# A change to a kernel

A Trainium2 kernel in raw Bass. Each change is traced through the code before it is run; then its result is given, and at the end why.

## The inputs

From the reference program:

~~~python
D_MODEL = 1024
BATCH = 1
SEQ = 256
DEPTH = 4
N_MIXERS = 3
N_MLA_LAYERS = (DEPTH + 2) // 3
N_SWA_LAYERS = (DEPTH + 1) // 3
N_FOX_LAYERS = DEPTH // 3
BLOCK = 128
NEG_INF = -1e30
RMS_EPS = 1e-6
LN_EPS = 1e-5
DEEPNORM_ALPHA = (2 * DEPTH) ** 0.25
DEEPNORM_BETA = (8 * DEPTH) ** -0.25
MLA_HEADS = 16
MLA_NOPE_DIM = 64
MLA_ROPE_DIM = 32
MLA_V_DIM = 64
MLA_Q_RANK = 384
MLA_KV_RANK = 256
ROPE_THETA = 10000.0
MLA_WIDTH = MLA_HEADS * MLA_V_DIM
MLA_IN = MLA_Q_RANK + MLA_KV_RANK + MLA_ROPE_DIM + MLA_WIDTH
SWA_Q_HEADS = 16
SWA_KV_HEADS = 4
SWA_GROUP = SWA_Q_HEADS // SWA_KV_HEADS
SWA_HEAD_DIM = 64
WINDOW = 128
SWA_WIDTH = SWA_Q_HEADS * SWA_HEAD_DIM
SWA_KV_WIDTH = SWA_KV_HEADS * SWA_HEAD_DIM
SWA_IN = 2 * SWA_WIDTH + 2 * SWA_KV_WIDTH
FOX_HEADS = 16
FOX_HEAD_DIM = 64
FOX_WIDTH = FOX_HEADS * FOX_HEAD_DIM
FOX_IN = 4 * FOX_WIDTH + FOX_HEADS
DEPTH_2 = 1
POOL_WINDOWS = (2, 4, 8, 16)
POOL_GROUPS = len(POOL_WINDOWS)
POOL_WIDTH = D_MODEL // 2
EPS = 1e-6
def setup_inputs(seed=0):
    out = dict(first_inputs(seed))
    for name, value in second_inputs(seed + 1).items():
        if name != "x":
            out[name + "_2"] = value
    return out
def setup_inputs(seed=0):
    import zlib
    import numpy as np
    out = dict(_drawn_inputs(seed))
    spreads = {}
    factors = {'mla_q_norm': 8.0,
     'mla_kv_norm': 8.0,
     'swa_sinks': 8.0,
     'b_ada_2': 4.449,
     'norm_mix_g_2': 8.0,
     'pool_scale_2': 3.227,
     'norm_ffn_g_2': 23.878,
     'norm_final_g_2': 7.813}
    for name, (base, spread) in spreads.items():
        noise = np.random.default_rng([zlib.crc32(name.encode()), seed]).standard_normal(out[name].shape)
        drawn = base * np.exp(spread * noise) if base else spread * noise
        out[name] = jnp.asarray(drawn.astype(out[name].dtype))
    for name, factor in factors.items():
        out[name] = (out[name] * factor).astype(out[name].dtype)
    return out
~~~

## The kernel

This version passes the check below. Parts that the changes do not touch are left out, as marked.

~~~python
import concourse.bass as bass
import numpy as np
from concourse import mybir
from contextlib import ExitStack
F32 = mybir.dt.float32
F32R = mybir.dt.float32r
U32 = mybir.dt.uint32
BF16 = mybir.dt.bfloat16
ALU = mybir.AluOpType
ACT = mybir.ActivationFunctionType
AX = mybir.AxisListType
P = 128
S = 256
B = S // P
D = 1024
KD = D // P
DEPTH = 4
# ... lines 18 to 21 left out
HEADS = 16
HD = 64
Q_RANK, KV_RANK, ROPE = 384, 256, 32
MLA_DK = HD + ROPE
MLA_IN = Q_RANK + KV_RANK + ROPE + D
LATENT = Q_RANK + KV_RANK
MLA_GATE = LATENT + ROPE
SWA_KV = 4
SWA_GROUP = HEADS // SWA_KV
WINDOW = 128
MOBA_HEADS = 8
AW = MOBA_HEADS * HD
# ... lines 34 to 36 left out
PEER_HEADS = 8
GT = 4
NKEYS = 128
TOPK = 16
HK = PEER_HEADS * TOPK
COLS = 512
CK = 4
# ... lines 44 to 50 left out
ADA_UNITS = 6 * D // COLS // DEPTH
# ... lines 52 to 96 left out
class Unit:
    def __init__(self, plan, kind, dst, how, ktiles=KD, cols=COLS, pieces=0, k0=0, col0=0, tiles=4, width=P, pair=None):
        self.kind, self.dst, self.how = kind, dst, how
        self.ktiles, self.cols, self.pieces, self.k0, self.col0 = ktiles, cols, pieces, k0, col0
        self.tiles, self.width = tiles, width
        self.n = len(plan)
        self.pair = self.n % PAIRS if pair is None else pair
        same = [u for u in plan if u.pair == self.pair]
        self.before = same[-1] if same else None
        last = plan[-1].count if plan else {"act": 0, "dve": 0}
        self.count = dict(last)
        self.pieces_done = (plan[-1].pieces_done if plan else 0) + pieces
# ... lines 109 to 121 left out
def build(nc, x_in, stream, table_in, bands_in, ln_in, mla_norm_in, sinks_in, wf_in, bf_in, c_in, bada_in, g2_in,
          pool_w_in, pool_scale_in, aug_in, keys_in, x_spill, mod_rows, out):
    n_chunks = stream.shape[0]
    with ExitStack() as ctx:
        def sb(name, shape, dt=F32):
            return ctx.enter_context(nc.sbuf_tensor(name, shape, dt))
        def sem(name):
            return ctx.enter_context(nc.semaphore(name))
# ... lines 130 to 150 left out
        c_col = sb("c_col", [P, KD])
        bf = sb("bf", [HEADS, 1])
        banks = ctx.enter_context(nc.psum_tensor("banks", [P, 8, COLS], F32))
# ... lines 154 to 174 left out
        mla = dict(h=cut(0, B, MLA_IN), q=cut(3392, B, HEADS * MLA_DK), kv=cut(6464, B, HEADS * 2 * HD),
                   k=cut(10560, B, HEADS * MLA_DK), qT=cut(13632, HEADS, S), kT=cut(17728, HEADS, S),
                   o=cut(10560, B, D), tmp=cut(27200, 4, HEADS, 16), g=cut(28224, LATENT))
        attn = dict(qT=cut(0, KD, S), kT=cut(2048, KD, S), v=cut(4096, B, D), gate=cut(6144, B, D),
                    o=cut(8192, B, D), aug=cut(13056, 2, S))
        aug = cut(13568, 2, S)
        forget = cut(10240, 3, S)[0:HEADS]
        ada_sum = [cut(21824, COLS), cut(32256, COLS), cut(26624, COLS)]
        moba = dict(mod=cut(0, 6, D), h=cut(6144, B, D), u=cut(8192, B, AW), q=cut(9216, B, AW), k=cut(10240, B, AW),
# ... lines 184 to 187 left out
        peer = dict(h=cut(6144, B, D), qT=cut(8192, 2 * PEER_HEADS, S), keys=cut(12288, 2 * PEER_HEADS * NKEYS),
                    scores=cut(28672, B, 2 * PEER_HEADS, NKEYS), pick=cut(22528, B, 3, HK),
# ... lines 190 to 206 left out
        def turn_units(dstT, tiles, width=P, how=COPY2, t_at=0):
            found = []
            for t0 in range(0, tiles, 4):
                n = min(4, tiles - t0)
                cuts = [(t_at + t0, t_at + t0 + min(n, 2))] + ([(t_at + t0 + 2, t_at + t0 + n)] if n > 2 else [])
                dst = [cut if dstT is None else dstT[0:width, cut[0]:cut[1]] for cut in cuts]
                found.append(Unit(plan, "turn", dst, how[:len(dst)], col0=t0, tiles=n, width=width))
            return found
        def split_turn_units(tiles, t_at=0):
            return turn_units(None, tiles, how=SPLIT2, t_at=t_at)
        def token_units(dst, width, how=COPY2, pieces=4, **k):
            return [Unit(plan, "token", [dst[:, b, c:min(c + COLS, width)] for b in range(B)], how,
                         cols=min(COLS, width - c), pieces=pieces, **k) for c in range(0, width, COLS)]
# ... lines 220 to 231 left out
        layers = []
        for l in range(DEPTH):
            kind = ("mla", "swa", "fox")[l % 3]
            L = dict(kind=kind, l=l)
            L["xT"] = split_turn_units(KD)
            if kind == "mla":
                L["w_in"] = token_units(mla["h"], MLA_IN)
                L["cT"] = split_turn_units(5)
# ... lines 240 to 252 stand in the diff
                L["f"] = [Unit(plan, "own", [forget[:, 0]], [("dve", "add_bias")])]
# ... lines 254 to 261 stand in the diff
        M = dict(kind="moba", l=DEPTH)
        M["hT"] = split_turn_units(KD)
        M["u"] = token_units(moba["u"], AW)
        M["q"] = token_units(moba["q"], AW)
        M["k"] = token_units(moba["k"], AW)
        M["v"] = token_units(moba["v"], AW)
        M["gates"] = token_units(moba["gates"], 2 * D, SIGM2)
        M["diffT"] = [Unit(plan, "own", [moba["diffT"][:, 0:2], moba["diffT"][:, 2:4]], COPY2)]
# ... lines 270 to 290 left out
        piece_landed = [sem(f"piece_landed{s}") for s in range(RAW * CK // PK)]
# ... lines 292 to 297 left out
        squares_ready, latent_ready, gate_silu = sem("squares_ready"), sem("latent_ready"), sem("gate_silu")
        q_roped, k_roped, k_built = sem("q_roped"), sem("k_roped"), sem("k_built")
        queries_turned = sem("queries_turned")
        scores_full, scores_taken, max_ready = sem("scores_full"), sem("scores_taken"), sem("max_ready")
        probs_ready, probsT_full, probsT_ready = sem("probs_ready"), sem("probsT_full"), sem("probsT_ready")
        out_full, out_taken = sem("out_full"), sem("out_taken")
        f_abs, f_exp, aug_ready = sem("f_abs"), sem("f_exp"), sem("aug_ready")
# ... lines 305 to 316 left out
        def wait_full(eng, unit):
            if unit.pieces:
                eng.wait_ge(piece_used, unit.pieces_done)
            else:
                eng.wait_ge(unit_full, unit.fulls)
        def wait_put(eng, units):
            for e in ("act", "dve"):
                counts = [part[e] for u in units for part in u.part_count if e in part]
                if counts:
                    eng.wait_ge(evac_sem[e], max(counts))
# ... lines 327 to 329 left out
        ADA_CHUNKS = ADA_UNITS * KD // CK
# ... lines 331 to 334 left out
        HALF = NKEYS // 2
        @block.sync
        def _(sp):
# ... lines 338 to 340 left out
            for L in layers:
# ... lines 342 to 347 left out
                for use, n in order:
                    for half in range(2):
# ... lines 350 to 352 left out
                        sp.dma_start(half_raw(s), stream[n][:, half * PIECE:(half + 1) * PIECE]).then_inc(piece_landed[s], 16)
# ... lines 354 to 361 left out
            with sp.Fori(at // RAW, n_chunks // RAW) as turn:
                for s in range(RAW):
                    for half in range(2):
                        sp.wait_ge(piece_lo, 2 * RAW * turn - 2 * RAW + 2 * s + half + 1 - 2 * DEPTH * ADA_CHUNKS)
                        sp.dma_start(half_raw(2 * s + half), stream[RAW * turn + s][:, half * PIECE:(half + 1) * PIECE]).then_inc(
# ... lines 367 to 372 left out
        def _(pool):
# ... lines 374 to 379 left out
            def rotate_queries(b):
# ... lines 381 to 389 left out
                pool.tensor_tensor(tmp[3], x1, sin, ALU.mult).then_inc(queries_turned, 1)
# ... lines 391 to 401 left out
            for l in range(DEPTH):
                for i in range(ADA_UNITS):
                    n = ADA_UNITS * l + i
                    if l:
                        pool.wait_ge(mod_stored, 16 * ADA_UNITS * l)
# ... lines 407 to 409 left out
                if layers[l]["kind"] == "mla":
                    pool.wait_ge(tables_loaded, 16)
                    pool.wait_ge(k_roped, l // 3 + 1)
                    wait_put(pool, layers[l]["q_up"])
# ... lines 414 to 422 left out
                for i in range(ADA_UNITS):
                    n = ADA_UNITS * l + i
                    wait_put(pool, [layers[l]["ada"][i // 2]])
# ... lines 426 to 435 left out
            pool.wait_ge(mod_stored, 16 * DEPTH * ADA_UNITS)
# ... lines 437 to 449 left out
        def _(pe):
# ... lines 451 to 458 left out
            def drop_piece(mm):
                piece[0] += 1
                mm.then_inc(piece_used, 1)
# ... lines 462 to 465 left out
            def project(unit, late=()):
                bank_free(unit)
                two = [bank_of(unit, 0), bank_of(unit, 1)]
                k = 0
                for _ in range(unit.pieces):
                    if k == KD // 2:
                        wait_put(pe, late)
                    w = take_piece()
                    for kt in range(min(PK, unit.ktiles - k)):
                        first, last = k == 0, k == unit.ktiles - 1
                        a = unit.k0 + k
                        if unit.kind == "token":
                            for b in range(B):
                                mm = parts_product(two[b][:, 0:unit.cols], [x[:, a, b * P:(b + 1) * P] for x in (xT_hi, xT_lo)],
                                                   [x[:, kt, 0:unit.cols] for x in w], first, last)
                        elif unit.kind == "feature":
                            for t in range(4):
                                mm = parts_product(two[t // 2][:, (t % 2) * S:(t % 2 + 1) * S],
                                                   [x[:, kt, t * P:(t + 1) * P] for x in w], [xT_hi[:, a], xT_lo[:, a]],
                                                   first and t % 2 == 0, last, skip_group_check=True)
                        else:
                            for t in range(2):
                                mm = parts_product(two[0][:, t * S:(t + 1) * S], [x[:, kt, t * P:(t + 1) * P] for x in w],
                                                   [xT_hi[:, a], xT_lo[:, a]], first and t == 0, last, skip_group_check=True)
                            for b in range(B):
                                mm = parts_product(two[1][:, b * 256:(b + 1) * 256],
                                                   [x[:, a, b * P:(b + 1) * P] for x in (xT_hi, xT_lo)],
                                                   [x[:, kt, 256:512] for x in w], first and b == 0, last, skip_group_check=True)
                        k += 1
                    drop_piece(mm)
            def turn(unit, src):
                bank_free(unit)
                for t in range(unit.tiles):
                    for b in range(B):
                        c = (unit.col0 + t) * unit.width
                        mm = pe.transpose(bank_of(unit, t // 2)[0:unit.width, (t % 2) * S + b * P:(t % 2) * S + (b + 1) * P],
                                          src[:, b, c:c + unit.width], ident)
                mm.then_inc(unit_full, 1)
            heads_done = [0]
            landed_place, place = [], 0
            for L in layers:
                landed_place += [place + L["chunks"] + RING // PK + n for n in range(ADA_CHUNKS)]
                place += L["chunks"] + ADA_CHUNKS + 2 * D // COLS
# ... lines 509 to 521 stand in the diff
                mm.then_inc(ada_used, 1)
            def ada_rows(l):
                pe.wait_ge(ada_summed, ADA_UNITS * (l + 1))
                pe.wait_ge(out_taken, heads_done[0])
                for i in range(ADA_UNITS):
# ... lines 527 to 550 stand in the diff
                    if g >= 1:
                        pe.wait_ge(probsT_ready, g)
                    for c in range(3):
                        mm = pe.transpose(banks[:, 6, c * P:(c + 1) * P], probs[:, g % 2, c * P:(c + 1) * P], ident)
                    mm.then_inc(probsT_full, 1)
                def outputs(h):
                    g = g0 + h
                    pe.wait_ge(probsT_ready, g + 1)
                    if g >= 1:
                        pe.wait_ge(out_taken, g)
                    o = banks[:, 7, 0:2 * HD]
                    pt = probsT[:, g % 2]
                    pe.matmul(o[:, 0:HD], pt[:, 0:P], v(h, 0), start=True, stop=True, skip_group_check=True)
                    pe.matmul(o[:, HD:2 * HD], pt[:, P:2 * P], v(h, 0), start=False, stop=False, skip_group_check=True)
# ... lines 565 to 576 stand in the diff
                        outputs(i - 2)
                heads_done[0] += heads
            pe.wait_ge(x_loaded, 16)
            pe.wait_ge(kept_loaded, 16)
            for L in layers:
                l = L["l"]
                for c, u in enumerate(L["xT"]):
# ... lines 584 to 587 left out
                if L["kind"] == "mla":
                    for i, u in enumerate(L["w_in"]):
                        project(u, L["xT"][1:] if i == 0 else ())
                    pe.wait_ge(latent_ready, l // 3 + 1)
                    for u in L["cT"]:
                        turn(u, mla["h"])
# ... lines 594 to 621 stand in the diff
                        project(u, L["xT"][1:] if i == 0 else ())
                    pe.wait_ge(wf_split, 1)
                    unit = L["f"][0]
                    bank_free(unit)
                    for k in range(KD):
# ... lines 627 to 638 stand in the diff
                for u in L["oT"]:
                    turn(u, o)
                wait_put(pe, L["oT"][0:1])
                for i, u in enumerate(L["out"]):
                    project(u, L["oT"][1:] if i == 0 else ())
                ada_rows(l)
            for c, u in enumerate(M["hT"]):
# ... lines 646 to 654 left out
            for g in range(PG):
                for b in range(B):
                    mm = pe.matmul(bank_of(unit, g // 2)[:, (g % 2) * S:(g % 2 + 1) * S], moba["u"][:, b, g * P:(g + 1) * P],
                                   moba["bands"][:, b, g], start=(g % 2 == 0 and b == 0), stop=(b == B - 1), skip_group_check=True)
            mm.then_inc(unit_full, 1)
# ... lines 660 to 662 left out
            for g in range(PG):
                mm = pe.matmul(bank_of(unit, g // 2)[:, (g % 2) * S:(g % 2 + 1) * S], moba["pw"][:, g], moba["diffT"][:, g],
                               start=(g % 2 == 0), stop=True, skip_group_check=True)
            mm.then_inc(unit_full, 1)
            pe.wait_ge(q_roped, 3)
            for u in M["qT"]:
                turn(u, moba["q"])
            pe.wait_ge(k_built, 3)
# ... lines 671 to 679 stand in the diff
            wait_put(pe, M["mixT"])
            for u in M["pool"]:
                project(u)
            wait_put(pe, M["oT"])
            for u in M["attn"]:
                project(u)
# ... lines 686 to 699 left out
            for j4, u in enumerate(E["scores"]):
                bank_free(u)
                for b in range(B):
                    for j in range(4):
                        mm = pe.matmul(bank_of(u, b)[:, j * P:(j + 1) * P], peer["qT"][:, 4 * j4 + j, b * P:(b + 1) * P],
                                       peer["keys"][:, (4 * j4 + j) * NKEYS:(4 * j4 + j + 1) * NKEYS], start=(j == 0), stop=True,
                                       skip_group_check=True)
                mm.then_inc(unit_full, 1)
            assert piece[0] == FIRST_U and FIRST_U % RING == 0
            def first_table(j, s):
# ... lines 710 to 712 left out
                for k in range(KD):
                    mm = parts_product(banks[:, s, 0:S], [x[:, k] for x in w], [xT_hi[:, k], xT_lo[:, k]], k == 0, k == KD - 1)
                mm.then_inc(piece_used, 1)
            def gates(m, s):
                pe.wait_ge(hot_ready, m + s + 1)
                pe.wait_ge(g_taken, m + s + 1)
                for t in range(GT):
                    for part in range(3):
                        mm = pe.matmul(banks[:, 4 + s % 2, t * HALF:(t + 1) * HALF], hot2[:, s % 2, t // 2, :, t % 2], hot1[:, s % 2, part, t // 2, :, t % 2],
                                       start=(t == 0 and part == 0), stop=(part == 2), skip_group_check=True)
                mm.then_inc(g_full, 1)
            def second_table(j, s):
                pe.wait_ge(piece_lo, FIRST_V + j + s + 1)
                pe.wait_ge(hidden_lo, j + s + 1)
                for b in range(B):
                    for d in range(D // COLS):
                        mm = parts_product(banks[:, 2 * b + d], [x[:, s, b * P:(b + 1) * P] for x in (xT_hi, xT_lo)],
                                           [x[:, s, d * COLS:(d + 1) * COLS] for x in (w_hi, w_lo)],
                                           False, False, skip_group_check=True)
                mm.then_inc(piece_used, 1)
            wait_put(pe, E["scores"])
# ... lines 734 to 737 left out
            pe.wait_ge(out_taken, heads_done[0])
            pe.wait_ge(probsT_ready, heads_done[0])
# ... lines 740 to 758 left out
        def _(act):
# ... lines 760 to 768 left out
            def split_ahead(pieces):
                while done[0] < pieces + RING:
                    if done[0] >= RING:
                        act.wait_ge(piece_used, done[0] - RING + 1)
                    earlier = sum(done[0] >= L["out"][0].pieces_done - L["out"][0].pieces + RING for L in layers)
                    split_piece(done[0] // RING * RING, done[0] % RING, earlier * ADA_LANDED // DEPTH)
                    done[0] += 1
            def evacuate(unit):
                split_ahead(unit.pieces_done - 1)
                evacuate_only(unit)
                split_ahead(unit.pieces_done)
            def evacuate_only(unit):
                for part, (engine, how) in enumerate(unit.how):
# ... lines 782 to 792 left out
                    if how == "pool_scale":
                        act.wait_ge(moba_loaded, 48)
                        for t in range(2):
                            ins = act.activation(xT_hi[:, dst[0] + t], bank_of(unit, part)[:, t * S:(t + 1) * S], ACT.Copy,
                                                 scale=moba["ps"][:, dst[0] + t:dst[0] + t + 1])
# ... lines 798 to 803 left out
                    if how == "scaled":
                        act.activation(dst, src, ACT.Copy, scale=HD ** -0.5).then_inc(evac_act, 1)
# ... lines 806 to 808 left out
            heads_done = [0]
            def attention(heads, kind, last_gate=None):
                g0 = heads_done[0]
                for i in range(heads + 1):
                    if i < heads:
                        g = g0 + i
                        act.wait_ge(max_ready, g + 1)
                        if g >= 2:
                            act.wait_ge(probsT_full, g - 1)
                        if g >= 4:
                            act.wait_ge(out_taken, g - 3)
                        if kind == "swa":
                            act.activation(sink_exp[:, g % 4], neg_max[:, g % 4], ACT.Exp, bias=sink[:, i:i + 1])
                        for b, (lo, hi) in enumerate(((0, P), (P, 3 * P))):
# ... lines 823 to 836 stand in the diff
                act.activation(small[:, 0:B], src, ACT.Sqrt, bias=small[:, eps:eps + 1], scale=scale).then_inc(dev_ready, 1)
            root = 0
            act.wait_ge(c_loaded, 16)
            act.activation(c_col[:, :], c_col[:, :], ACT.Silu).then_inc(c_silu, 1)
            act.wait_ge(eps_ready, 1)
            for L in layers:
# ... lines 843 to 846 left out
                if L["kind"] == "mla":
# ... lines 848 to 855 left out
                    act.activation(small[:, 14:16], small[:, 10:12], ACT.Sqrt, bias=small[:, 5:6],
                                   scale=1.0 / KV_RANK).then_inc(squares_ready, 1)
# ... lines 858 to 863 left out
                    ins.then_inc(gate_silu, 1)
                    act.wait_ge(k_roped, l // 3 + 1)
                    for b, u in enumerate(L["kv_up"]):
                        if b < B:
                            kh = mla["k"][:, b].rearrange("p (h d) -> p h d", d=MLA_DK)
                            ins = act.activation(kh[:, :, HD:],
                                                 mla["h"][:, b, LATENT:MLA_GATE].unsqueeze(1).broadcast_to([P, HEADS, ROPE]), ACT.Copy)
# ... lines 871 to 877 stand in the diff
                    for u in L["q"] + L["kv"] + L["gate"][:1]:
                        evacuate(u)
                    split_ahead(L["gate"][1].pieces_done - 1)
                    evacuate_only(L["gate"][1])
                else:
                    for u in L["q"]:
                        evacuate(u)
# ... lines 885 to 898 left out
            def mean_square(x):
# ... lines 900 to 904 left out
                act.activation(small[:, 0:B], small[:, 8:8 + B], ACT.Sqrt, bias=small[:, 5:6], scale=1.0 / D).then_inc(dev_ready, 1)
# ... lines 906 to 959 left out
            act.activation(small[:, 0:B], small[:, 8:8 + B], ACT.Sqrt, bias=small[:, 5:6], scale=1.0 / D).then_inc(dev_ready, 1)
        @block.vector
        def _(dve):
# ... lines 963 to 980 left out
            def split_ahead(pieces):
                while done[0] < pieces + RING:
                    split_next()
            def evacuate(unit):
                split_ahead(unit.pieces_done - 1)
                evacuate_only(unit)
                split_ahead(unit.pieces_done)
            def evacuate_only(unit):
                for part, (engine, how) in enumerate(unit.how):
# ... lines 990 to 993 left out
                    bank = bank_of(unit, part)
# ... lines 995 to 1038 left out
                    elif how == "gate1":
                        dve.wait_ge(evac_dve, unit.part_count[part]["dve"] - 1)
                        link(dve.tensor_tensor(gated[:, 0], src, moba["mod"][:, 2, unit.col0:unit.col0 + COLS], ALU.mult))
                        ins = dve.tensor_tensor(dst, dst, gated[:, 0], ALU.add)
                    ins.then_inc(evac_dve, 1)
            heads_done = [0]
            gated = s_sb[:, :, :].rearrange("p a n -> p (a n)")[:, 0:COLS].unsqueeze(1)
            def ada_unit(n):
# ... lines 1047 to 1055 stand in the diff
                        dve.wait_ge(scores_full, g0 + h - 1)
                    r = HD * (h % 2)
                    dve.tensor_scalar(attn["aug"][r:r + 48, h % 2], aug[r:r + 48, 0], const("headrow")[r:r + 48, h:h + 1], None,
                                      ALU.mult).then_inc(aug_ready, 1)
                def scale_mask(h):
                    g = g0 + h
                    if kind == "fox" and h + 1 < heads:
                        head_rows(h + 1)
                    dve.wait_ge(scores_full, g + 1)
                    if g >= 2:
                        dve.wait_ge(probs_ready, g - 1)
                    raw_scores = banks[:, 4 + g % 2, 0:384]
                    if kind == "swa":
                        slope = float(2.0 ** (-8.0 * (h + 1) / HEADS))
                        ins = dve.scalar_tensor_tensor(out=s_sb[:, g % 2], in0=const("dist"), scalar=-slope, in1=raw_scores,
                                                       op0=ALU.mult, op1=ALU.add)
                    else:
                        ins = dve.scalar_tensor_tensor(out=s_sb[:, g % 2], in0=raw_scores, scalar=scale, in1=const("causal"),
                                                       op0=ALU.mult, op1=ALU.add)
                    ins.then_inc(scores_taken, 1)
                    dve.wait_ge(scores_taken, g + 1)
                    dve.tensor_reduce(neg_max[:, g % 4, 0:1], s_sb[:, g % 2, 0:P], AX.X, ALU.max, negate=True)
                    b = dve.tensor_reduce(neg_max[:, g % 4, 1:2], s_sb[:, g % 2, P:3 * P], AX.X, ALU.max, negate=True)
                    if kind == "swa":
                        link(b)
                        b = dve.tensor_scalar(neg_max[:, g % 4], neg_max[:, g % 4], neg_sink[:, h:h + 1], None, ALU.min)
                    b.then_inc(max_ready, 1)
                def normalise(h):
# ... lines 1084 to 1090 left out
                    for b in range(B):
                        src = banks[:, 7, b * HD:(b + 1) * HD]
                        if gate is None:
                            ins = dve.tensor_scalar(o[:, b, h * HD:(h + 1) * HD], src, r[:, b:b + 1], None, ALU.mult)
                        else:
                            ins = dve.scalar_tensor_tensor(out=o[:, b, h * HD:(h + 1) * HD], in0=src, scalar=r[:, b:b + 1],
                                                           in1=gate[:, b, h * HD:(h + 1) * HD], op0=ALU.mult, op1=ALU.mult)
# ... lines 1098 to 1113 stand in the diff
                note(dve.tensor_tensor(tmp[1], x2, sin, ALU.mult))
                note(dve.tensor_tensor(tmp[2], x2, cos, ALU.mult))
                link(dve.tensor_tensor(tmp[3], x1, sin, ALU.mult))
                note(dve.tensor_tensor(x1, tmp[0], tmp[1], ALU.subtract))
                ins = dve.tensor_tensor(x2, tmp[2], tmp[3], ALU.add)
                link(ins)
                if last is not None:
                    dve.sem_inc(last, 1)
# ... lines 1122 to 1166 left out
                dve.sem_inc(h_ready, 1)
            dve.memset(small[:, 4:5], LN_EPS)
            dve.memset(small[:, 5:6], RMS_EPS).then_inc(eps_ready, 1)
            for L in layers:
                l = L["l"]
# ... lines 1172 to 1177 stand in the diff
                    dve.wait_ge(squares_ready, l // 3 + 1)
                    dve.wait_ge(norm_loaded, 16 * (l // 3 + 1))
                    link(dve.reciprocal(small[:, 12:16], small[:, 12:16]))
                    for b in range(B):
                        for a, (lo, hi) in enumerate(((0, Q_RANK), (Q_RANK, LATENT))):
                            note(dve.scalar_tensor_tensor(out=mla["h"][:, b, lo:hi], in0=mla["h"][:, b, lo:hi],
# ... lines 1184 to 1188 left out
                    for b in range(B):
                        kr = mla["h"][:, b, LATENT:MLA_GATE]
                        rotate(kr[:, 0:16], kr[:, 16:32], const("mcos")[:, 16 * b:16 * b + 16], const("msin")[:, 16 * b:16 * b + 16],
                               [mla["tmp"][:, t, 0] for t in range(4)], None)
                    dve.sem_inc(k_roped, 1)
                    for u in L["w_in"][2:] + L["cT"] + L["q_up"]:
# ... lines 1195 to 1214 stand in the diff
                    wait_put(dve, L["f"])
                    z, t = forget[:, 0], forget[:, 1]
                    link(dve.tensor_scalar(t, z, -1.0, None, ALU.mult))
                    dve.tensor_tensor(t, t, z, ALU.max).then_inc(f_abs, 1)
                    link(dve.tensor_scalar(z, z, 0.0, None, ALU.min))
                    for u in L["k"]:
                        evacuate(u)
                    dve.wait_ge(f_exp, 1)
                    link(dve.tensor_tensor(z, z, forget[:, 2], ALU.subtract))
                    link(dve.tensor_tensor_scan(t, const("ones")[0:HEADS], z, 0.0, ALU.mult, ALU.add))
                    dve.wait_ge(aug_loaded, 16)
                    for r in (0, HD):
# ... lines 1227 to 1236 stand in the diff
            dve.wait_ge(mod_loaded, 16)
            dve.wait_ge(g2_loaded, 16)
            modulate(moba["h"], gain, moba["mod"][:, 1], moba["mod"][:, 0])
            for u in M["hT"]:
                evacuate_only(u)
            for u in M["u"] + M["q"] + M["k"] + M["v"] + M["gates"] + M["diffT"] + M["mixT"]:
                evacuate(u)
# ... lines 1244 to 1260 left out
            dve.wait_ge(probs_ready, heads_done[0])
            for u in M["attn"]:
                evacuate(u)
            wait_put(dve, M["attn"])
# ... lines 1265 to 1274 left out
            wait_put(dve, E["scores"])
# ... lines 1276 to 1284 left out
            for b in range(B):
# ... lines 1286 to 1331 left out
                dve.tensor_tensor(peer_exp[:, b], cv[:, b], cv[:, b, :, 0:1].broadcast_to(wide), ALU.subtract).then_inc(shifted_ready, 1)
# ... lines 1333 to 1348 left out
            for b in range(B):
# ... lines 1350 to 1353 left out
                dve.tensor_tensor(peer["pick"][:, b, 2].rearrange("p (h k) -> p h k", k=TOPK), peer_exp[:, b],
                                  small[:, 16 + 8 * b:24 + 8 * b].unsqueeze(2).broadcast_to(wide), ALU.mult).then_inc(pick_ready, 1)
# ... lines 1356 to 1360 left out
            def one_hot(half, m, s):
# ... lines 1362 to 1364 left out
                if half or s:
                    dve.wait_ge(hot_ready, half * HALF + m + s)
                dve.tensor_tensor(match1, keys_rep[:, half * HALF:(half + 1) * HALF].unsqueeze(1).broadcast_to(mine),
                                  picks[0].broadcast_to(mine), ALU.is_equal).then_inc(key_matched, 1)
                dve.tensor_tensor(hot2[:, s % 2], keys_rep.unsqueeze(1).broadcast_to(every), picks[1].broadcast_to(every), ALU.is_equal)
                dve.wait_ge(key_matched, half * HALF + m + s + 1)
# ... lines 1371 to 1373 left out
            def gate_hidden(half, m, s):
                dve.wait_ge(g_full, half * HALF + m + s + 1)
                mine = hidden[:, half * HALF:(half + 1) * HALF, bass.ds(GT * m + GT * s, GT)]
                dve.tensor_tensor(mine, mine, banks[:, 4 + s % 2, 0:GT * HALF].rearrange("p (t n) -> p n t", t=GT),
                                  ALU.mult).then_inc(g_taken, 1)
# ... lines 1379 to 1420 left out
            for b in range(B):
                dve.scalar_tensor_tensor(out=y_end[:, b], in0=x_end[:, b], scalar=small[:, 2 + b:3 + b], in1=final_gain,
                                         op0=ALU.mult, op1=ALU.mult).then_inc(rms_ready, 1)
# ... lines 1424 to 1447 left out
    heads = [8 * (i // 4) + 4 * f + i % 4 for i in range(8) for f in range(2)]
# ... lines 1449 to 1497 left out
~~~

## The check

Each version is built for the chip and then run in the instruction-level simulator with its race detector on. The run must end, and the outputs must be finite and agree with the reference within bounds. A version can fail by a data race, a semaphore race, a deadlock, NaN or inf, wrong values, a read of memory that it has not written, or a refusal by the build. The simulator fills memory that was never written with NaN and refuses most reads of bytes that still belong to an earlier tile. The race detector takes semaphore waits and drains, with what follows from them, as order. Queue order serves between TensorE's matmuls and transposes, except in the row-tile case below; on another engine it does not order a compute instruction's write after an earlier compute instruction's read, whatever the distance. It also counts as data races, when nothing orders them, two engines on one PSUM bank and 32-partition quadrant, reads included; two matmuls from different row tiles of one tiling mode into one bank and quadrant; and two Pool instructions in which different Q7 cores both read or both write the same 16 partitions, the cores being counted from each operand's start partition. A wait on an engine's compute instruction covers its earlier compute instructions. Most reads of SBUF or PSUM bytes last written under another tensor's name are refused, padding included.

## Change 1, to the kernel above

~~~diff
--- before.py
+++ after.py
@@ -240,13 +240,15 @@
                 L["q_up"] = token_units(mla["q"], HEADS * MLA_DK, ktiles=3, pieces=2)
                 L["kv_up"] = [Unit(plan, "token", [heads_of(b, c, c + COLS // P) for b in range(B)], HEADS2, pieces=1, ktiles=2, k0=3)
                               for c in range(0, HEADS, COLS // P)]
+                L["kT"] = turn_units(mla["kT"], HEADS, MLA_DK)
                 L["qT"] = turn_units(mla["qT"], HEADS, MLA_DK)
-                L["kT"] = turn_units(mla["kT"], HEADS, MLA_DK)
+                L["late"] = L["qT"][2:]
                 L["oT"] = split_turn_units(KD)
             elif kind == "swa":
                 L["q"] = feature_units(attn["qT"], KD, [("act", "scaled"), ("dve", "scaled")])
                 L["kv"] = [Unit(plan, "mixed", [attn["kT"][:, 0:2], attn["v"][:, :, 0:256]], COPY2, pieces=4)]
                 L["gate"] = token_units(attn["gate"], D, SILU2)
+                L["late"] = L["gate"]
                 L["oT"] = split_turn_units(KD)
             else:
                 L["q"] = feature_units(attn["qT"], KD)
@@ -254,8 +256,11 @@
                 L["k"] = feature_units(attn["kT"], KD)
                 L["v"] = token_units(attn["v"], D)
                 L["gate"] = token_units(attn["gate"], D, SILU2)
+                L["late"] = L["gate"]
                 L["oT"] = split_turn_units(KD)
             L["chunks"] = (plan[-1].pieces_done - (layers[-1]["out"][-1].pieces_done if layers else 0)) // 2
+            last = L["late"][1].pair
+            L["ada_banks"] = [2 - 2 * last, 3 - 2 * last, 2 * last]
             L["out"] = residual_units()
             L["ada"] = ada_units()
             layers.append(L)
@@ -509,13 +514,14 @@
             summed = [0]
             def ada_chunk(i):
                 n, place = summed[0], landed_place[summed[0]]
+                bank = layers[n // ADA_CHUNKS]["ada_banks"][i // (KD // CK)]
                 if n == 0:
                     pe.wait_ge(c_silu, 1)
                 for j in range(CK):
                     if j % PK == 0:
                         pe.wait_ge(piece_landed[place % RAW * 2 + j // PK], 16 * (place // RAW + 1))
                     k = i % (KD // CK) * CK + j
-                    mm = pe.matmul(banks[32 * j:32 * (j + 1), i // (KD // CK)], c_col[:, k:k + 1].broadcast_to([P, 32]),
+                    mm = pe.matmul(banks[32 * j:32 * (j + 1), bank], c_col[:, k:k + 1].broadcast_to([P, 32]),
                                    raw[:, place % RAW, j * COLS:(j + 1) * COLS], start=(k < CK), stop=(k >= KD - CK),
                                    tile_position=(0, 32 * j), skip_group_check=True)
                 summed[0] += 1
@@ -527,24 +533,27 @@
                     mm = pe.matmul(banks[:, 4 + i], const("ones")[:, 0:P], ada_sum[i], start=True, stop=True)
                     if i:
                         mm.then_inc(unit_full, 1)
-            def attention(heads, q, k, v, fox=False, ada=0, gate=()):
+            def scores(h, q, k, fox=False):
+                g = heads_done[0] + h
+                if g >= 2:
+                    pe.wait_ge(scores_taken, g - 1)
+                bank = banks[:, 4 + g % 2]
+                qh, kh = q(h), k(h)
+                if fox:
+                    pe.wait_ge(aug_ready, h + 1)
+                for cols, qb, n in (((0, P), 0, P), ((P, 3 * P), 1, 2 * P)):
+                    mm = pe.matmul(bank[:, cols[0]:cols[1]], qh[:, qb * P:(qb + 1) * P], kh[:, 0:n],
+                                   start=(qb == 0), stop=not fox, skip_group_check=True)
+                    if fox:
+                        r = HD * (h % 2)
+                        mm = pe.matmul(bank[:, cols[0]:cols[1]], attn["aug"][r:r + 48, h % 2, qb * P:(qb + 1) * P],
+                                       aug[r:r + 48, 1, 0:n], start=False, stop=True, skip_group_check=True)
+                mm.then_inc(scores_full, 1)
+            def first_scores(q, k, fox=False):
+                for h in range(2):
+                    scores(h, q, k, fox)
+            def attention(heads, q, k, v, fox=False, ada=0, late=()):
                 g0 = heads_done[0]
-                def scores(h):
-                    g = g0 + h
-                    if g >= 2:
-                        pe.wait_ge(scores_taken, g - 1)
-                    bank = banks[:, 4 + g % 2]
-                    qh, kh = q(h), k(h)
-                    if fox:
-                        pe.wait_ge(aug_ready, h + 1)
-                    for cols, qb, n in (((0, P), 0, P), ((P, 3 * P), 1, 2 * P)):
-                        mm = pe.matmul(bank[:, cols[0]:cols[1]], qh[:, qb * P:(qb + 1) * P], kh[:, 0:n],
-                                       start=(qb == 0), stop=not fox, skip_group_check=True)
-                        if fox:
-                            r = HD * (h % 2)
-                            mm = pe.matmul(bank[:, cols[0]:cols[1]], attn["aug"][r:r + 48, h % 2, qb * P:(qb + 1) * P],
-                                           aug[r:r + 48, 1, 0:n], start=False, stop=True, skip_group_check=True)
-                    mm.then_inc(scores_full, 1)
                 def turn_probs(h):
                     g = g0 + h
                     pe.wait_ge(probs_ready, g + 1)
@@ -565,12 +574,15 @@
                     pe.matmul(o[:, HD:2 * HD], pt[:, 2 * P:3 * P], v(h, 1), start=False, stop=True,
                               skip_group_check=True).then_inc(out_full, 1)
                 for i in range(heads + 2):
-                    if i < heads:
-                        scores(i)
-                    if i == 1:
-                        wait_put(pe, gate)
-                    if i % 2 == 1 and i // 2 < ada:
-                        ada_chunk(i // 2)
+                    if ada and i == 0:
+                        wait_put(pe, late[:1])
+                        ada_chunk(0)
+                    if i != 1 and max(i + 1, 2) < heads:
+                        scores(max(i + 1, 2), q, k, fox)
+                    if ada and i == 5:
+                        wait_put(pe, late)
+                    if i % 2 == 1 and 2 <= i // 2 <= ada:
+                        ada_chunk(i // 2 - 1)
                     if 1 <= i <= heads:
                         turn_probs(i - 1)
                     if i >= 2:
@@ -594,28 +606,35 @@
                     wait_put(pe, L["cT"])
                     for u in L["q_up"] + L["kv_up"]:
                         project(u)
+                    pe.wait_ge(k_built, l // 3 + 1)
+                    for u, ready in zip(L["kT"], L["kv_up"]):
+                        wait_put(pe, [ready])
+                        turn(u, mla["k"])
                     pe.wait_ge(q_roped, l // 3 + 1)
-                    for u in L["qT"]:
+                    for u in L["qT"][:2]:
                         turn(u, mla["q"])
-                    pe.wait_ge(k_built, l // 3 + 1)
-                    wait_put(pe, L["kv_up"])
-                    for u in L["kT"]:
-                        turn(u, mla["k"])
-                    wait_put(pe, L["qT"] + L["kT"])
-                    attention(HEADS, lambda h: mla["qT"][0:MLA_DK, h], lambda h: mla["kT"][0:MLA_DK, h],
-                              lambda h, b: mla["kv"][:, b, 2 * HD * h + HD:2 * HD * (h + 1)], ada=ADA_CHUNKS)
+                    wait_put(pe, L["kT"] + L["qT"][:1])
+                    queries, keys = lambda h: mla["qT"][0:MLA_DK, h], lambda h: mla["kT"][0:MLA_DK, h]
+                    first_scores(queries, keys)
+                    for u in L["qT"][2:]:
+                        turn(u, mla["q"])
+                    wait_put(pe, L["qT"][1:2])
+                    attention(HEADS, queries, keys, lambda h, b: mla["kv"][:, b, 2 * HD * h + HD:2 * HD * (h + 1)],
+                              ada=ADA_CHUNKS, late=L["late"])
                     o = mla["o"]
                 elif L["kind"] == "swa":
-                    for i, u in enumerate(L["q"] + L["kv"] + L["gate"]):
+                    for i, u in enumerate(L["q"] + L["kv"] + L["gate"][:1]):
                         project(u, L["xT"][1:] if i == 0 else ())
                     wait_put(pe, L["q"] + L["kv"])
                     def half(h):
                         return HD * (h // SWA_GROUP % 2)
-                    attention(HEADS,
-                              lambda h: attn["qT"][half(h):half(h) + HD, h // 8 * 4 + h % 4],
-                              lambda h: attn["kT"][half(h):half(h) + HD, h // 8],
-                              lambda h, b: attn["v"][:, b, HD * (h // SWA_GROUP):HD * (h // SWA_GROUP + 1)], ada=ADA_CHUNKS,
-                              gate=L["gate"])
+                    queries = lambda h: attn["qT"][half(h):half(h) + HD, h // 8 * 4 + h % 4]
+                    keys = lambda h: attn["kT"][half(h):half(h) + HD, h // 8]
+                    first_scores(queries, keys)
+                    project(L["gate"][1])
+                    attention(HEADS, queries, keys,
+                              lambda h, b: attn["v"][:, b, HD * (h // SWA_GROUP):HD * (h // SWA_GROUP + 1)],
+                              ada=ADA_CHUNKS, late=L["late"])
                     o = attn["o"]
                 else:
                     for i, u in enumerate(L["q"]):
@@ -627,12 +646,15 @@
                         mm = parts_product(bank_of(unit, 0)[0:HEADS, 0:S], [wf_hi[:, k], wf_lo[:, k]], [xT_hi[:, k], xT_lo[:, k]],
                                            k == 0, k == KD - 1)
                     mm.then_inc(unit_full, 1)
-                    for u in L["k"] + L["v"] + L["gate"]:
+                    for u in L["k"] + L["v"] + L["gate"][:1]:
                         project(u)
                     wait_put(pe, L["q"] + L["k"] + L["v"])
-                    attention(HEADS, lambda h: attn["qT"][HD * (h % 2):HD * (h % 2 + 1), h // 2],
-                              lambda h: attn["kT"][HD * (h % 2):HD * (h % 2 + 1), h // 2],
-                              lambda h, b: attn["v"][:, b, HD * h:HD * (h + 1)], fox=True, ada=ADA_CHUNKS, gate=L["gate"])
+                    queries = lambda h: attn["qT"][HD * (h % 2):HD * (h % 2 + 1), h // 2]
+                    keys = lambda h: attn["kT"][HD * (h % 2):HD * (h % 2 + 1), h // 2]
+                    first_scores(queries, keys, True)
+                    project(L["gate"][1])
+                    attention(HEADS, queries, keys, lambda h, b: attn["v"][:, b, HD * h:HD * (h + 1)], fox=True,
+                              ada=ADA_CHUNKS, late=L["late"])
                     o = attn["o"]
                 pe.wait_ge(out_taken, heads_done[0])
                 pe.wait_ge(ada_summed, ADA_UNITS * (l + 1))
@@ -671,9 +693,10 @@
             for u in M["kT"]:
                 turn(u, moba["k"])
             wait_put(pe, M["qT"] + M["kT"] + M["v"])
-            attention(MOBA_HEADS, lambda h: moba["qT"][HD * (h % 2):HD * (h % 2 + 1), h // 2],
-                      lambda h: moba["kT"][HD * (h % 2):HD * (h % 2 + 1), h // 2],
-                      lambda h, b: moba["v"][:, b, HD * h:HD * (h + 1)])
+            queries = lambda h: moba["qT"][HD * (h % 2):HD * (h % 2 + 1), h // 2]
+            keys = lambda h: moba["kT"][HD * (h % 2):HD * (h % 2 + 1), h // 2]
+            first_scores(queries, keys)
+            attention(MOBA_HEADS, queries, keys, lambda h, b: moba["v"][:, b, HD * h:HD * (h + 1)])
             pe.wait_ge(out_taken, heads_done[0])
             for u in M["oT"]:
                 turn(u, moba["o"])
@@ -823,14 +846,14 @@
                             ins = act.activation(probs[:, g % 2, lo:hi], s_sb[:, g % 2, lo:hi], ACT.Exp,
                                                  bias=neg_max[:, g % 4, b:b + 1], accum_out=row_sum[:, g % 4, b:b + 1])
                         ins.then_inc(probs_ready, 1)
-                    if i == 0 and last_gate is not None:
-                        split_ahead(last_gate.pieces_done)
                     if i >= 1:
                         g = g0 + i - 1
                         act.wait_ge(probsT_full, g + 1)
                         if g >= 2:
                             act.wait_ge(out_full, g - 1)
                         act.activation(probsT[:, g % 2], banks[:, 6, 0:384], ACT.Copy).then_inc(probsT_ready, 1)
+                    if i == 2 and last_gate is not None:
+                        split_ahead(last_gate.pieces_done)
                 heads_done[0] += heads
             def deviation(n, scale, eps, src):
                 act.wait_ge(var_ready, n)
@@ -871,7 +894,7 @@
                             if b == B - 1:
                                 ins.then_inc(k_built, 1)
                         evacuate(u)
-                    for u in L["qT"] + L["kT"]:
+                    for u in L["kT"] + L["qT"]:
                         evacuate(u)
                 elif L["kind"] == "swa":
                     act.wait_ge(fox_loaded, 48)
@@ -1047,9 +1070,10 @@
                 dve.wait_ge(ada_used, 2 * n + 2)
                 dve.wait_ge(bada_loaded, 16 * ADA_UNITS * (n // ADA_UNITS + 1))
                 t = ada_sum[n % ADA_UNITS]
-                dve.scalar_tensor_tensor(out=t, in0=banks[:, n % ADA_UNITS], scalar=1.0 / 32, in1=t, op0=ALU.mult,
+                bank = layers[n // ADA_UNITS]["ada_banks"][n % ADA_UNITS]
+                dve.scalar_tensor_tensor(out=t, in0=banks[:, bank], scalar=1.0 / 32, in1=t, op0=ALU.mult,
                                          op1=ALU.add).then_inc(ada_summed, 1)
-            def attention(heads, kind, scale, o, gate, ada=None, gate_units=()):
+            def attention(heads, kind, scale, o, gate, ada=None, between=None, gate_ready=None, last_split=None):
                 g0 = heads_done[0]
                 def head_rows(h):
                     if h >= 2:
@@ -1098,16 +1122,21 @@
                     ins.then_inc(out_taken, 1)
                 if kind == "fox":
                     head_rows(0)
-                for i in range(heads + 2):
+                for h in range(2):
+                    scale_mask(h)
+                if between is not None:
+                    between()
+                for i in range(2, heads + 2):
                     if i < heads:
                         scale_mask(i)
-                    if i == 0 and gate_units:
-                        split_ahead(gate_units[-1].pieces_done)
-                        wait_put(dve, gate_units)
+                    if i == 2 and gate_ready is not None:
+                        gate_ready()
+                    if i == 3 and last_split is not None:
+                        last_split()
                     if i >= 2:
                         normalise(i - 2)
-                    if ada is not None and i % 4 == 0 and 1 <= i // 4 <= ADA_UNITS:
-                        ada_unit(ADA_UNITS * ada + i // 4 - 1)
+                    if ada is not None and i % 4 == 0 and 2 <= i // 4 <= ADA_UNITS + 1:
+                        ada_unit(ADA_UNITS * ada + i // 4 - 2)
                 heads_done[0] += heads
             def rotate(x1, x2, cos, sin, tmp, last):
                 note(dve.tensor_tensor(tmp[0], x1, cos, ALU.mult))
@@ -1172,6 +1201,8 @@
                 for u in L["xT"]:
                     evacuate_only(u)
                 split_ahead(L["xT"][-1].pieces_done)
+                def gates_landed():
+                    wait_put(dve, L["gate"])
                 if L["kind"] == "mla":
                     for u in L["w_in"][0:2]:
                         evacuate(u)
@@ -1195,20 +1226,24 @@
                         evacuate(u)
                     for u in L["kv_up"]:
                         evacuate(u)
-                    for u in L["qT"] + L["kT"]:
-                        evacuate(u)
                     if l == 0:
                         dve.wait_ge(fox_loaded, 48)
                         note(dve.tensor_scalar(neg_sink[:, :], sink[:, :], -1.0, None, ALU.mult))
                         link(dve.tensor_copy(wf_hi[:, :, :], wf[:, :, :]))
                         dve.tensor_tensor(wf_lo[:, :, :], wf[:, :, :], wf_hi[:, :, :].bitcast(F32), ALU.subtract).then_inc(wf_split, 1)
-                    dve.wait_ge(gate_silu, l // 3 + 1)
-                    attention(HEADS, "mla", float(MLA_DK ** -0.5), mla["o"], mla["h"][:, :, MLA_GATE:], l)
+                    for u in L["kT"] + L["qT"][:2]:
+                        evacuate(u)
+                    def queries_left():
+                        for u in L["qT"][2:]:
+                            evacuate(u)
+                    attention(HEADS, "mla", float(MLA_DK ** -0.5), mla["o"], mla["h"][:, :, MLA_GATE:], l, queries_left,
+                              lambda: dve.wait_ge(gate_silu, l // 3 + 1))
                 elif L["kind"] == "swa":
-                    for u in L["q"] + L["kv"]:
+                    for u in L["q"] + L["kv"] + L["gate"][:1]:
                         evacuate(u)
-                    split_ahead(L["gate"][1].pieces_done - 1)
-                    attention(HEADS, "swa", HD ** -0.5, attn["o"], attn["gate"], l, L["gate"])
+                    attention(HEADS, "swa", HD ** -0.5, attn["o"], attn["gate"], l,
+                              lambda: split_ahead(L["gate"][1].pieces_done - 1), gates_landed,
+                              lambda: split_ahead(L["gate"][1].pieces_done))
                 else:
                     for u in L["q"] + L["f"]:
                         evacuate(u)
@@ -1227,10 +1262,11 @@
                         note(dve.tensor_scalar(aug[r + 32:r + 32 + HEADS, 0], t, 8.0, None, ALU.mult))
                         note(dve.tensor_scalar(aug[r:r + HEADS, 1], t, -8.0, None, ALU.mult))
                     settle()
-                    for u in L["v"]:
+                    for u in L["v"] + L["gate"][:1]:
                         evacuate(u)
-                    split_ahead(L["gate"][1].pieces_done - 1)
-                    attention(HEADS, "fox", HD ** -0.5, attn["o"], attn["gate"], l, L["gate"])
+                    attention(HEADS, "fox", HD ** -0.5, attn["o"], attn["gate"], l,
+                              lambda: split_ahead(L["gate"][1].pieces_done - 1), gates_landed,
+                              lambda: split_ahead(L["gate"][1].pieces_done))
                 for u in L["oT"]:
                     evacuate(u)
                 layer_norm(l)
~~~

### Trace

1. Hunks in order.
- Plan: MLA lists `kT` before `qT`; each layer gains `L["late"]` (`qT[2:]` or `gate`) and `L["ada_banks"]`.
- `ada_chunk`: the PSUM bank comes from `ada_banks`.
- PE attention: `scores` is lifted out, `first_scores` issues heads 0 and 1 early, and later scores and ada chunks are shifted.
- PE layers: MLA turns keys per `kv_up` unit, then queries in two halves; swa and fox project `gate[1]` after the first scores.
- PE moba: `first_scores`, then attention.
- ACT: `split_ahead(last_gate...)` moves from i = 0 to i = 2; MLA evacuates `kT` before `qT`.
- DVE: `ada_unit` reads the new bank and runs later; attention peels two heads and gains three callbacks; call sites change.

2. Constants. ADA_UNITS = 6·1024/512/4 = 3, KD//CK = 2, so ADA_CHUNKS = 6. Attention occupies banks 4 to 7, so ordinary units alternate over pairs 0 and 1, banks 0–1 and 2–3. The definitions of `PAIRS` and `bank_of` are left out; the formula `2 - 2 * last` agrees with this layout.

3. Ada banks. If `last` = 1, the banks are [0, 1, 2]; if 0, [2, 3, 0]. The first two belong to `late[0]`, the third to `late[1]`, because consecutive plan units alternate. PE uses `layers[n // ADA_CHUNKS]` with n from 0 to 23, DVE `layers[n // ADA_UNITS]` with n from 0 to 11: the same layer, and `i // 2` matches `n % 3`.

4. Do all six chunks run? Chunk 0 is at i = 0; `2 <= i // 2 <= 6` on odd i gives i = 5, 7, 9, 11, 13 and chunks 1 to 5. No chunk repeats or is missed.

5. Can chunk 0 collide with an evacuation? `wait_put(pe, late[:1])` precedes it, so both banks of that pair are drained. `late[1]` may still be read, but in the other pair. Chunks 4 and 5 enter that pair at i = 11 and 13, behind `wait_put(pe, late)` at i = 5. Between chunk 0 (start) and chunk 1 (accumulating) no other matmul targets that bank: scores use 4 and 5, probabilities 6, outputs 7. The four column tiles of a chunk are disjoint quadrants, as before.

6. DVE ada reads: `2 <= i // 4 <= 4` with i % 4 = 0 gives i = 8, 12, 16, units 0, 1, 2, all below heads + 2 = 18. Unit 0 waits `ada_used` for chunk 1, which PE issues at i = 5; unit 1 needs chunk 3 (PE i = 9); unit 2 needs chunk 5 (PE i = 13). By DVE i = 8, `normalise(6)` already needs PE output from i = 8. No new cycle arises. Before `oT` reuses the banks, the kept `pe.wait_ge(ada_summed, ADA_UNITS * (l + 1))` closes the read.

7. Score sequence. `first_scores` gives 0 and 1; i = 0 gives 2; i = 1 gives none; i = 2 gives 3; i = 14 gives 15; i = 15 tests 16 < 16 and stops. For moba, i = 6 gives 7. `heads_done[0]` is raised only after the loop, so g is consistent. Head 2 waits `scores_taken >= g0 + 1`, freeing the bank of head 0. The right release is awaited each time.

8. DVE peel. Heads 0 and 1 are masked, then `between`, then i from 2. The mask and normalise order is the old one. The i == 0 gate wait and split went away; `gate_ready` at i = 2 stands before `normalise(0)`, the first gate reader printed.

9. Fox startup: PE `scores` for h = 1 waits `aug_ready` 2. DVE runs `head_rows(0)`, then `scale_mask(0)` calls `head_rows(1)` before waiting for scores, giving 2. `head_rows(2)` in `scale_mask(1)` waits `scores_full >= g0 + 1` before overwriting slot 0. PE does not wait on `gate[1]` before these scores.

10. Does `project(L["gate"][1])` after the first scores deadlock? DVE and ACT evacuate `gate[0]` first, whose second `split_ahead` reaches `gate[0].pieces_done + RING`, covering the four pieces of `gate[1]` if RING is at least 4 (its line is left out). DVE `between` then waits only on pieces of `gate[1]` already used, and PE projects them without needing DVE past head 1. ACT `evacuate_only(gate[1])` waits for the same projection. The fox part of the ACT program is left out.

11. Last split. Old place was i = 0 on both engines. ACT at i = 2 needs head 2's maximum (DVE i = 2, before its gate wait) and the transposed probabilities of head 1 (PE i = 2). DVE splits at i = 3, after mask 3, whose scores are issued at PE i = 2. PE first needs more raw space at chunk 1, i = 5. Chunk 0 sits at place `chunks + RING // PK`; at that point all but the last piece ahead of it has been split, so its slot is free given at least two raw slots. PE i = 5 needs head 4 taken, at DVE i = 4, after the split. The chain runs forward only.

12. MLA keys. `turn_units` over 16 heads gives four `kT` units, and `kv_up` has four units of four heads, so `zip` pairs equal head ranges. `k_built` comes after both token blocks' rotary copies and is waited on before the first turn; `wait_put(pe, [ready])` covers each unit's own part. By the fourth turn all V in `mla["kv"]` is also covered, before any output.

13. MLA queries. Heads 0 and 1 lie in `qT[0]`, awaited with `kT`. `qT[1]` holds heads 4 to 7 and is awaited before attention. At i = 5 scores(6) is issued before the `late` wait, still in `qT[1]`; scores(8) is at i = 7, after it. `q_roped` still precedes every query turn. Evacuation order equals plan order on both engines (kv_up, kT, qT[:2], qT[2:]), so the counts hold.

14. Overlay: `mla["o"]` shares 10560 onward with `mla["k"]`. `normalise(0)` writes after `out_full`, and PE attaches that behind all four key turns; a wait on PE covers its earlier instructions, and PE itself awaited both engines' key writes.

15. Moving `gate_silu` later on DVE: could its scratch use race ACT? Score 0 follows PE's `wait_put` of `kT`, which covers ACT's earlier work, gate activation included. The wf block moved ahead touches only `wf`, `wf_hi`, `wf_lo`, `sink` and `neg_sink`, with its own `fox_loaded` wait and link.

16. The moba DVE call is left out; it has no ada or gate units in the printed design, so the new defaults fit a plain call. Space does not grow.

17. Weighing: no printed line yields a race or a cycle. The riskiest new access is ada chunk 0 in the pair just freed while its neighbour is still evacuating; `wait_put(pe, late[:1])` closes it. The remaining doubt lies in the omitted ACT fox code and ring constants. The forecast is a pass.

Verdict before the run: it passes the check (chance of passing: 86 in 100).

### Result

The version passed the check. It also gave the right result on a Trainium2 chip.

## Why change 1 passed

A near version deadlocked:

~~~text
DeadlockException: Deadlock detected!
simulate(): machine quiescent with 15 timeline(s) still parked — deadlock:
  Core 0: PE waits for SP, SP waits for DVE, DVE waits for PE.
  The program has branches, so an instruction said to be still to come may never run.
  Core 0: PE is stuck at I-1962 (Matmult, kernel.py:524): piece_landed1 (Sem117) is 288 and must be >= 304. SP I-197 (DMACopy, kernel.py:358) would add 16, but SP is stuck at it; 28 more instructions would add to it.
[cut]
~~~

From that version to this one (the hunks that bear on the fault; 3 others are left out):

~~~diff
--- before.py
+++ after.py
@@ -1132,8 +1132,10 @@
                     if i == 2 and gate_ready is not None:
                         gate_ready()
+                    if i == 3 and last_split is not None:
+                        last_split()
                     if i >= 2:
                         normalise(i - 2)
-                    if ada is not None and i % 4 == 0 and 1 <= i // 4 <= ADA_UNITS:
-                        ada_unit(ADA_UNITS * ada + i // 4 - 1)
+                    if ada is not None and i % 4 == 0 and 2 <= i // 4 <= ADA_UNITS + 1:
+                        ada_unit(ADA_UNITS * ada + i // 4 - 2)
                 heads_done[0] += heads
             def rotate(x1, x2, cos, sin, tmp, last):
@@ -1263,5 +1266,6 @@
                         evacuate(u)
                     attention(HEADS, "fox", HD ** -0.5, attn["o"], attn["gate"], l,
-                              lambda: split_ahead(L["gate"][1].pieces_done - 1), gates_landed)
+                              lambda: split_ahead(L["gate"][1].pieces_done - 1), gates_landed,
+                              lambda: split_ahead(L["gate"][1].pieces_done))
                 for u in L["oT"]:
                     evacuate(u)
~~~

The easiest place to break was the order between the weight split on DVE and PE's ada chunks. `between` in swa and fox stops at `split_ahead(L["gate"][1].pieces_done - 1)`, which leaves the last piece before the ada chunks unsplit. SP cannot refill that half of its raw slot until DVE splits it.

The near version had no `last_split`, so DVE would split again only at `oT`, after attention. Its message shows the cycle: PE parked at an ada matmul on `piece_landed1` (288, needs 304), SP waiting for DVE, DVE for PE. An odd index is the second half of a chunk, which matches one missing piece. The threshold 304 = 16·19 gives `place // RAW` = 18. With two raw slots, place 36 is likely the second ada chunk of the swa layer.

Here `if i == 3 and last_split is not None: last_split()` runs before `normalise(1)`. The last things DVE needs from PE to get there are scores 3 and output 0, both issued by PE at i = 2. PE now asks for chunk 1 at i = 5, and `scores(6)` there already needs head 4 taken, which DVE does after the split. The rule comes from the code's waits and the message; whether `last_split` alone would have sufficed is not run, since the diff also moves the ada units four steps later on DVE and three hunks are left out.

The trace in hindsight. The forecast was right. Step 11 decided it: it names "all but the last piece" as split, chunk 1 as the first to need more raw space, and the split at DVE i = 3 before PE i = 5. Recounted: chunks at i = 0, 5, 7, 9, 11, 13; ada units at 8, 12, 16; scores 2 at i = 0, 3 at i = 2, 15 at i = 14. Step 2 (pairs), step 10 (RING), step 11 (at least two raw slots) and step 16 (moba call) rested on left-out lines. The pass settles their doubts for the simulator; the reported chip run gave the right result.

To carry over. When ring splits are moved around an attention loop, find the last piece left unsplit, the load that refills its slot and the first matmul that waits for that load; the splitting engine must reach the split without needing anything PE issues after that matmul.
